# A change to a kernel

A Trainium2 kernel in Tile. Each change is traced through the code before it is run; then its result is given, and at the end why.

## The inputs

From the reference program:

~~~python
D_MODEL = 1024
BATCH = 1
SEQ = 4096
DEPTH = 1
MIX_WIDTH = D_MODEL
GLA_HEADS = 4
GLA_WIDTH = MIX_WIDTH // 2
GLA_DV = GLA_WIDTH // GLA_HEADS
GLA_DK = GLA_DV // 2
GLA_QK = GLA_HEADS * GLA_DK
GLA_GATE_RANK = 16
GLA_GATE_NORM = 16.0
GDN_HEADS = 4
GDN_WIDTH = MIX_WIDTH - GLA_WIDTH
GDN_DK = GDN_WIDTH // GDN_HEADS
GDN_DV = GDN_DK
CONV_WIDTH = 4
CHUNK = 64
LN_EPS = 1e-5
RMS_EPS = 1e-6
ALPHA = (2.0 * DEPTH) ** 0.25
BETA_INIT = (8.0 * DEPTH) ** -0.25
IN_SIZES = (
    GLA_QK,
    GLA_QK,
    GLA_WIDTH,
    GLA_GATE_RANK,
    GLA_WIDTH,
    3 * GDN_WIDTH,
    GDN_HEADS,
    GDN_HEADS,
    GDN_WIDTH,
)
IN_COLS = sum(IN_SIZES)
kernel_name = 'hymba_gla_gdn_deepnorm_adaln'
_first_inputs = setup_inputs
_narrow_inputs = setup_inputs
~~~

The reference program's inputs, by name, type and shape:

~~~text
x: float32 [1, 4096, 1024]
c: float32 [1, 1024]
w_ada: float32 [1, 1024, 3072]
b_ada: float32 [1, 3072]
w_in: float32 [1, 1024, 3608]
gla_w_gate_up: float32 [1, 16, 256]
gla_b_gate: float32 [1, 256]
gla_norm_w: float32 [1, 128]
gdn_conv_w: float32 [1, 4, 1536]
gdn_a_log: float32 [1, 4]
gdn_dt_bias: float32 [1, 4]
gdn_norm_w: float32 [1, 128]
w_out: float32 [1, 1024, 1024]
ln_w: float32 [1, 1024]
ln_b: float32 [1, 1024]
~~~

## The kernel

This version passes the check below. Parts that the changes do not touch are left out, as marked.

~~~python
import math
from contextlib import ExitStack
import numpy as np
import concourse.bass as bass
import concourse.bacc as _bacc
import concourse.tile as _tile
from concourse import mybir
from concourse.masks import make_identity
from concourse._compat import with_exitstack
from concourse.bass_utils import run_bass_kernel_spmd as _run
F32 = mybir.dt.float32
F32R = mybir.dt.float32r
AF = mybir.ActivationFunctionType
ALU = mybir.AluOpType
PSUM = bass.MemoryType.PSUM
DRAM = bass.MemoryType.DRAM
P = 128
D = 1024
KT = D // P
TB = 512
ALPHA = 2.0 ** 0.25
RMS_EPS = 1e-6
LN_EPS = 1e-5
@with_exitstack
def tile_hybrid(ctx, tc, xp, x, c, wada, bada, w_gla, w_vl, w_gdn, w_out, wup, bgate,
                gla_nw, convw, a_log, dt_bias, gdn_nw, ln_w, ln_b, out):
    nc = tc.nc
    T = out.shape[0]
    NB = T // TB
    NCH = T // P
    mul, add, sub = ALU.mult, ALU.add, ALU.subtract
    ysp = nc.dram_tensor("y_spill", (NB, 4, P, 2, TB), F32).ap()
    hsp = nc.dram_tensor("h_spill", (NB, KT, P, 2, TB), F32).ap()
    dsp = nc.dram_tensor("d_spill", (2, NB, 8 * P), F32).ap()
    wsp = nc.dram_tensor("w_spill", (2, 4, P, 2, D), F32).ap()
    lrsp = nc.dram_tensor("lr_spill", (NB, 80, TB), F32).ap()
    usp = nc.dram_tensor("u_spill", (2, NB, 4, 8, 32, 32), F32).ap()
    rsp = nc.dram_tensor("r_spill", (2, NB, 4, 8, 32, 32), F32).ap()
    const = ctx.enter_context(tc.tile_pool(name="const", bufs=1))
    wpool = ctx.enter_context(tc.tile_pool(name="wpool", bufs=8))
    lnp = ctx.enter_context(tc.tile_pool(name="lnp", bufs=2))
    hpool = ctx.enter_context(tc.tile_pool(name="hpool", bufs=9))
    xpool = ctx.enter_context(tc.tile_pool(name="xpool", bufs=3))
    banks = {}
    def share_banks(ph, n):
        banks["proj"] = ph.enter_context(tc.tile_pool(name="pproj", bufs=n, space=PSUM))
        banks["work"] = ph.enter_context(tc.tile_pool(name="pwork", bufs=8 - n, space=PSUM))
    def proj_psum():
        return banks["proj"].tile([P, TB], F32, name="pp", tag="pp")
    def work_psum():
        return banks["work"].tile([P, TB], F32, name="pw", tag="pw")
    def tt(out, a, b, op):
        nc.vector.tensor_tensor(out=out, in0=a, in1=b, op=op)
    def stt(out, a, s, b, op0, op1):
        nc.vector.scalar_tensor_tensor(out=out, in0=a, scalar=s, in1=b, op0=op0, op1=op1)
    last_table = [None]
    def keep_after(ins, other, reason):
        tc.add_manual_dep(ins.ins, other.ins.name,
                          mybir.DependencyInfo(mybir.DependencyClass.NoSync, mybir.DependencyReason.DATA),
                          reason=reason)
    def in_order(ins):
        if last_table[0] is not None:
            keep_after(ins, last_table[0], "table order")
        last_table[0] = ins
    last_mm, side_after = [None], [None]
    def pe(ins):
        if side_after[0] is not None:
            keep_after(ins, side_after[0], "woven order")
        else:
            last_mm[0] = ins
    def mm(out, lhsT, rhs, start, stop):
        pe(nc.tensor.matmul(out, lhsT=lhsT, rhs=rhs, start=start, stop=stop))
    def transpose(out, in_, identity):
        pe(nc.tensor.transpose(out, in_=in_, identity=identity))
    def act(out, in_, func, **kw):
        ins = nc.scalar.activation(out=out, in_=in_, func=func, **kw)
        if func in (AF.Exp, AF.Ln, AF.Silu):
            in_order(ins)
    def load_table():
        in_order(nc.scalar.preload_act_table_set("natural_log_exp_and_others"))
    def load_silu():
        in_order(nc.scalar.preload_act_table_set("silu_and_others"))
    def copy_a(out, in_):
        nc.scalar.copy(out=out, in_=in_)
    ident = const.tile([P, P], F32, name="ident")
    make_identity(nc, ident)
    onecol = const.tile([P, 1], F32, name="onecol")
    nc.gpsimd.memset(onecol, 1.0)
    zerocol = const.tile([P, 1], F32, name="zerocol")
    nc.gpsimd.memset(zerocol, 0.0)
    lnepscol = const.tile([P, 1], F32, name="lnepscol")
    nc.gpsimd.memset(lnepscol, LN_EPS)
    half, minus_half = (const.tile([P, 8], F32, name=n) for n in ("half", "minus_half"))
    nc.gpsimd.memset(half, 0.5)
    nc.gpsimd.memset(minus_half, -0.5)
    grow = const.tile([P, D], F32, name="grow")
    def load_const(ap, shape, name):
        t = const.tile(shape, F32, name=name)
        nc.sync.dma_start(out=t, in_=ap)
        return t
    bada_sb = load_const(bada, [P, 24], "bada_sb")
    modc = const.tile([P, 24], F32, name="modc")
    def mod_col(cb, wt, j, k):
        t = 8 * j + k
        mc = modc[:, t:t + 1]
        nc.vector.scalar_tensor_tensor(out=wt, in0=wt, scalar=1.0, in1=cb, op0=mul, op1=mul, accum_out=mc)
        stt(mc, mc, 0.0 if j == 0 else 1.0, bada_sb[:, t:t + 1], add, add)
    def load_small():
        return (load_const(bgate, [P, 2], "bgate_sb"),
                load_const(gla_nw, [P, 1], "gnw"), load_const(gdn_nw, [P, 1], "dnw"),
                load_const(convw, [P, 12, 4], "convw_sb"),
                load_const(a_log.to_broadcast([P, 4]), [P, 4], "alog_sb"),
                load_const(dt_bias.to_broadcast([P, 4]), [P, 4], "dtb_sb"))
    def prep_w(src, scale=None):
        raw = xpool.tile([P, 1024], F32, name="raw", tag="x")
        nc.sync.dma_start(out=raw, in_=src)
        w = wpool.tile([P, 2, 1024], F32R, name="w", tag="w")
        if scale is None:
            copy_a(w[:, 0], raw)
            tt(w[:, 1], raw, w[:, 0].bitcast(F32), sub)
        else:
            act(w[:, 0], raw, AF.Copy, scale=scale)
            stt(w[:, 1], raw, scale, w[:, 0].bitcast(F32), mul, sub)
        return w
    def raw_out(i):
        raw = xpool.tile([P, 1024], F32, name="wo_raw", tag="x")
        nc.sync.dma_start(out=raw, in_=w_out[i // 4, i % 4])
        return raw
    def keep_out(i, raw):
        raw3 = raw.rearrange("p (k n) -> p k n", k=2)
        tt(raw3, raw3, grow[:, (i // 4) * TB:(i // 4) * TB + TB].unsqueeze(1).to_broadcast([P, 2, TB]), mul)
        hi = xpool.tile([P, 1024], F32R, name="wo_hi", tag="x")
        copy_a(hi, raw)
        lo = xpool.tile([P, 1024], F32R, name="wo_lo", tag="x")
        tt(lo, raw, hi.bitcast(F32), sub)
        nc.sync.dma_start(out=wsp[i // 4, i % 4][:, 0], in_=hi.bitcast(F32))
        nc.sync.dma_start(out=wsp[i // 4, i % 4][:, 1], in_=lo.bitcast(F32))
    def load_out(hf, i):
        w = wpool.tile([P, 2, 1024], F32R, name="w", tag="w")
        nc.sync.dma_start(out=w.bitcast(F32), in_=wsp[hf, i])
        return w
    def pair(pool):
        return pool.tile([P, 2, TB], F32R, name="h", tag="h")
    def halves(pool):
        def room(k):
            t = pair(pool)
            return t[:, 0], t[:, 1]
        return room
    def split(src, room):
        hi, lo = room
        copy_a(hi, src)
        tt(lo, src, hi.bitcast(F32), sub)
        return hi, lo
    def mod_split(xt, k):
        j = k % 2
        nc.vector.tensor_scalar(out=xt[:, j], in0=xt[:, j], scalar1=modc[:, 8 + k:9 + k],
                                scalar2=modc[:, k:k + 1], op0=mul, op1=add)
        t = pair(hpool)
        return split(xt[:, j], (t[:, 0], t[:, 1])), t
    def keep_h(b, tiles):
        for k, t in enumerate(tiles):
            nc.sync.dma_start(out=hsp[b, k], in_=t.bitcast(F32))
    def make_h(b):
        h, tiles = [], []
        for kk in range(4):
            xt = xpool.tile([P, 2, TB], F32, name="xt", tag="x")
            nc.sync.dma_start(out=xt, in_=xp[b, kk])
            for j in range(2):
                parts, t = mod_split(xt, 2 * kk + j)
                h.append(parts)
                tiles.append(t)
        keep_h(b, tiles)
        return h
    def load_h(b):
        h = []
        for k in range(KT):
            t = pair(hpool)
            nc.sync.dma_start(out=t.bitcast(F32), in_=hsp[b, k])
            h.append((t[:, 0], t[:, 1]))
        return h
    def mm3(ps, lhs, rhs, first, last):
        mm(ps, lhsT=lhs[0], rhs=rhs[0], start=first, stop=False)
        mm(ps, lhsT=lhs[0], rhs=rhs[1], start=False, stop=False)
        mm(ps, lhsT=lhs[1], rhs=rhs[0], start=False, stop=last)
    def proj_k(ps, w, h, k):
        cs = slice(k * P, (k + 1) * P)
        mm3(ps, (w[:, 0, cs], w[:, 1, cs]), h[k], k == 0, k == KT - 1)
    def weave(side, main):
        busy = True
        last_mm[0] = None
        while True:
            side_after[0] = last_mm[0] if busy else None
            n = next(side, None)
            side_after[0] = None
# ... lines 195 to 198 left out
        for _ in main:
            pass
    def power(pool, x, e, name):
        y = pool.tile([P, 8], F32, name=name, tag=name)
        nc.gpsimd.tensor_tensor(out=y, in0=x, in1=e, op=ALU.pow)
        return y
    abt = const.tile([P, NCH, 8], F32, name="abt")
    NC2 = 2 * NCH
    def gtile(name, dt=F32):
        return const.tile([P, 2, NC2], dt, name=name)
    beta, dmid, dneg, ed, edl, een = (gtile(n) for n in ("beta", "dmid", "dneg", "ed", "edl", "een"))
    def gate_scalars():
        tmp4 = xpool.tile([P, 8, P], F32, name="tmp4", tag="x")
        mle = tmp4[:, 0]
        nc.gpsimd.memset(mle, 1.0)
        nc.gpsimd.affine_select(out=mle, in_=mle, compare_op=ALU.is_ge, fill=0.0, base=0,
                                pattern=[[1, P]], channel_multiplier=-1)
        def v4(x):
            return x.rearrange("p q (n h) -> p n q h", h=2)
        def tmp(i):
            return tmp4[:, i, 0:2 * NC2].rearrange("p (q n) -> p q n", q=2)
        a_ = tmp(1)
        dtb4 = dtb_sb.rearrange("p (q h) -> p q h", q=2)
        ab_a = abt[:, :, 0:4].rearrange("p n (q h) -> p n q h", q=2)
        ab_b = abt[:, :, 4:8].rearrange("p n (q h) -> p n q h", q=2)
        tt(v4(a_), ab_a, dtb4.unsqueeze(1).to_broadcast([P, NCH, 2, 2]), add)
        sp = tmp(2)
        load_table()
        act(sp, a_, AF.Abs)
        act(sp, sp, AF.Exp, scale=-1.0)
        act(sp, sp, AF.Ln, bias=onecol)
        stt(sp.rearrange("p q n -> p (q n)"), a_.rearrange("p q n -> p (q n)"), 0.0,
            sp.rearrange("p q n -> p (q n)"), ALU.max, add)
        nega = tmp4[:, 4, 0:4]
        act(nega, alog_sb, AF.Exp)
        nc.vector.tensor_scalar_mul(out=nega, in0=nega, scalar1=-1.0)
        g_ = tmp(3)
        tt(v4(g_), v4(sp), nega.rearrange("p (q h) -> p q h", q=2).unsqueeze(1).to_broadcast([P, NCH, 2, 2]), mul)
        nc.vector.tensor_copy(out=v4(beta), in_=ab_b)
        act(beta, beta, AF.Exp, scale=-1.0)
        nc.vector.tensor_scalar_add(out=beta, in0=beta, scalar1=1.0)
        nc.vector.reciprocal(out=beta, in_=beta)
        gf = g_.rearrange("p q n -> p (q n)")
        pd = work_psum()
        mm(pd[:, 0:2 * NC2], lhsT=mle, rhs=gf, start=True, stop=True)
        act(ed.rearrange("p q n -> p (q n)"), pd[:, 0:2 * NC2], AF.Exp)
        pl = work_psum()
        mm(pl[:, 0:2 * NC2], lhsT=onecol.to_broadcast([P, P]), rhs=gf, start=True, stop=True)
        act(edl.rearrange("p q n -> p (q n)"), pl[:, 0:2 * NC2], AF.Exp)
        mgt = tmp4[:, 6]
        nc.vector.tensor_scalar(out=mgt, in0=mle, scalar1=-1.0, scalar2=1.0, op0=mul, op1=add)
        pn = work_psum()
        mm(pn[:, 0:2 * NC2], lhsT=mgt, rhs=gf, start=True, stop=True)
        act(een.rearrange("p q n -> p (q n)"), pn[:, 0:2 * NC2], AF.Exp)
        nc.vector.tensor_scalar_add(out=mle[0:P // 2], in0=mle[0:P // 2], scalar1=-1.0)
        pm = work_psum()
        mm(pm[:, 0:2 * NC2], lhsT=mle, rhs=gf, start=True, stop=True)
        nc.vector.tensor_copy(out=dmid.rearrange("p q n -> p (q n)"), in_=pm[:, 0:2 * NC2])
        nc.vector.tensor_scalar_mul(out=dneg, in0=dmid, scalar1=-1.0)
        pt = work_psum()
        transpose(pt[:, 0:P], in_=dmid.rearrange("p q n -> p (q n)"), identity=ident)
        rows = tmp4[:, 5]
        copy_a(rows, pt[:, 0:P])
        nc.sync.dma_start(out=dsp.rearrange("t b (n c) -> (t b n) c", c=P), in_=rows)
    with ExitStack() as ph:
        share_banks(ph, 3)
        gp = ph.enter_context(tc.tile_pool(name="gla", bufs=1))
        gp2 = ph.enter_context(tc.tile_pool(name="gla2", bufs=2))
        cb = gp.tile([P, D], F32, name="cb")
        nc.sync.dma_start(out=cb, in_=c.to_broadcast([P, D]))
        m64 = gp.tile([P, 64], F32, name="m64")
        nc.gpsimd.memset(m64, 1.0)
        for r in range(2):
            rows = slice(64 * r, 64 * r + 64)
            nc.gpsimd.affine_select(out=m64[rows], in_=m64[rows], compare_op=ALU.is_ge, fill=0.0,
                                    base=0, pattern=[[1, 64]], channel_multiplier=-1)
        rmask = gp.tile([P, TB], F32, name="rmask")
        nc.gpsimd.memset(rmask, 1.0)
        nc.gpsimd.memset(rmask.rearrange("p (n c) -> p n c", c=64)[:, :, 0:1], 0.0)
        wvl = gp.tile([P, 2, KT, 280], F32R, name="wvl")
        def prep_wvl(i):
            raw = gp.tile([P, D], F32, name="raw", tag="o")[:, 0:560].rearrange("p (k n) -> p k n", k=2)
            nc.sync.dma_start(out=raw, in_=w_vl[:, 2 * i:2 * i + 2])
            copy_a(wvl[:, 0, 2 * i:2 * i + 2], raw)
            nc.gpsimd.tensor_tensor(out=wvl[:, 1, 2 * i:2 * i + 2], in0=raw,
                                    in1=wvl[:, 0, 2 * i:2 * i + 2].bitcast(F32), op=sub)
        w80 = gp.tile([80, 256], F32R, name="w80")
        lrt = gp.tile([P, 4, 80], F32R, name="lrt")
        nc.gpsimd.memset(lrt.bitcast(F32), 0.0)
        def prep_up():
            raw = xpool.tile([P, D], F32, name="raw", tag="x")[0:80, 0:256]
            nc.gpsimd.memset(raw, 0.0)
            for r in range(3):
                nc.sync.dma_start(out=raw[32 * r:32 * r + 16], in_=wup)
            nc.vector.tensor_copy(out=w80, in_=raw)
            tt(w80[32:64], raw[32:64], w80[32:64].bitcast(F32), sub)
        def v_out(t, b, VS, g, ps):
            copy_a(VS[0:64, g, 0, :], ps[0:64, 0:256])
            copy_a(VS[64:128, g, 1, :], ps[64:128, 0:256])
            if t == 0:
                lr2 = lrt[:, g, 0:64].rearrange("p (r c) -> p r c", r=2)[:, :, 0:16]
                nc.vector.tensor_copy(out=lr2, in_=ps[:, 256:272].unsqueeze(1).to_broadcast([P, 2, 16]))
                tt(lrt[:, g, 64:80], ps[:, 256:272], lrt[:, g, 0:16].bitcast(F32), sub)
                nc.vector.tensor_copy(out=abt[:, 4 * b + g, :], in_=ps[:, 272:280])
        def lr_rows(t, b):
            lr = gp.tile([80, TB], F32R, name="lr", tag="lr")
            if t == 0:
                pt = work_psum()
                for g in range(4):
                    transpose(pt[0:80, g * P:(g + 1) * P], in_=lrt[:, g].bitcast(F32), identity=ident)
                copy_a(lr, pt[0:80])
            else:
                raw = gp.tile([P, TB], F32, name="lr_raw", tag="la")[0:80]
                nc.sync.dma_start(out=raw, in_=lrsp[b])
                copy_a(lr, raw)
            return lr
        def decays(t, lr):
            z = work_psum()
            mm(z, lhsT=w80[:, t * P:(t + 1) * P], rhs=lr, start=True, stop=True)
            la = gp.tile([P, TB], F32, name="la", tag="la")
            act(la, z, AF.Abs, bias=bgate_sb[:, t:t + 1])
            mz = gp.tile([P, TB], F32, name="mz", tag="mz")
            nc.vector.tensor_scalar(out=mz, in0=z, scalar1=bgate_sb[:, t:t + 1], scalar2=0.0,
                                    op0=add, op1=ALU.min)
            load_table()
            act(la, la, AF.Exp, scale=-1.0)
            act(la, la, AF.Ln, bias=onecol)
            tt(mz, mz, la, sub)
            bc = gp.tile([P, TB], F32, name="bc", tag="bc")
            nc.vector.tensor_tensor_scan(out=bc, data0=rmask, data1=mz, initial=0.0, op0=mul, op1=add)
            bc3 = bc.rearrange("p (n c) -> p n c", c=64)
            e2 = gp.tile([P, 8, 64], F32, name="e2", tag="e2")
            tt(e2, bc3, bc3[:, :, 31:32].to_broadcast([P, 8, 64]), sub)
            e1 = gp.tile([P, 8, 64], F32, name="e1", tag="la")
            act(e1, e2, AF.Exp, scale=1.0 / 16)
            e3 = gp.tile([P, 4, 2, 64], F32, name="e3", tag="e3")
            act(e3.rearrange("p g r c -> p (g r c)"), bc, AF.Exp, scale=1.0 / 16)
            act(e2, e2, AF.Exp, scale=-1.0 / 16)
            e4 = gp.tile([P, 8, 64], F32, name="e4", tag="e4")
            tt(e4, bc3[:, :, 63:64].to_broadcast([P, 8, 64]), bc3, sub)
            act(e4, e4, AF.Exp, scale=1.0 / 16)
            return e1, e2, e3, e4
        def from_q(qp, W, e1, e3):
# ... lines 342 to 356 left out
        def scale_k(kp, e2, e4):
            tt(e2, kp.rearrange("p (n c) -> p n c", c=64), e2, mul)
            tt(e4, kp.rearrange("p (n c) -> p n c", c=64), e4, mul)
            return e2, e4
        def from_k(kt_, kh, qt, W):
            pas = [work_psum().rearrange("p (g c) -> p g c", g=8) for _ in range(2)]
            for g in range(4):
                for r in range(2):
# ... lines 365 to 368 left out
            khf = kh.rearrange("p n c -> p (n c)")
            pt = work_psum()
            for g in range(4):
                transpose(pt[:, g * P:(g + 1) * P], in_=khf[:, g * P:(g + 1) * P], identity=ident)
            pt4 = pt.rearrange("p (g h c) -> p g h c", g=4, h=2)
            copy_a(W[0:64, :, 0, :, 0:64], pt4[0:64])
            copy_a(W[64:128, :, 1, :, 64:128], pt4[64:128])
            mb = m64.unsqueeze(1).to_broadcast([P, 4, 64])
            for hh in range(2):
                tt(W[0:64, :, 0, hh, 64:128], pas[hh][0:64, 0:4], mb[0:64], mul)
                tt(W[64:128, :, 1, hh, 0:64], pas[hh][64:128, 0:4], mb[64:128], mul)
        def values(t, b, wv, h, VS):
            nw = 256 if t else 280
            vps = [proj_psum() for _ in range(2)]
            for k in range(KT):
                for j in range(2):
                    values_k(vps[j][:, 0:nw], wv, h, k, j)
                yield
            for j in range(2):
                v_out(t, b, VS, j, vps[j])
            for g in range(2, 4):
                ps = proj_psum()
                for k in range(KT):
                    values_k(ps[:, 0:nw], wv, h, k, g)
                    if k % 2:
                        yield
                v_out(t, b, VS, g, ps)
        def values_k(ps, wv, h, k, g):
            ts_ = slice(g * P, (g + 1) * P)
            mm3(ps, (h[k][0][:, ts_], h[k][1][:, ts_]), (wv(0, k), wv(1, k)), k == 0, k == KT - 1)
        def chunks(W, VS, VS_next, o, ss):
            for n in range(8):
                g, r = n // 2, n % 2
                pm = work_psum()
                for hh in range(2):
                    mm(pm[:, hh * P:(hh + 1) * P], lhsT=W[:, g, r, hh, :],
                                     rhs=VS[:, g, r, hh * P:(hh + 1) * P], start=True, stop=True)
                if r == 0:
                    nc.vector.tensor_copy(out=VS[0:64, g, 1, :], in_=pm[0:64, 0:256])
                    copy_a(o[64:128, g, :], pm[64:128, 0:256])
                else:
                    if g < 3:
                        nc.vector.tensor_copy(out=VS[64:128, g + 1, 0, :], in_=pm[64:128, 0:256])
                    elif VS_next is not None:
                        nc.vector.tensor_copy(out=VS_next[64:128, 0, 0, :], in_=pm[64:128, 0:256])
                    copy_a(o[0:64, g, :], pm[0:64, 0:256])
                    sq = gp2.tile([P, 2, P], F32, name="sq", tag="sq")
                    o2 = o[:, g].rearrange("p (h v) -> p h v", h=2)
                    nc.gpsimd.tensor_tensor(out=sq, in0=o2, in1=o2, op=mul)
                    nc.vector.tensor_reduce(out=ss[:, 2 * g:2 * g + 2], in_=sq, op=add, axis=mybir.AxisListType.X)
                yield 2
        def finish(b, t, o, ss, sg):
            o8 = o.rearrange("p g (h v) -> p (g h) v", h=2)
            nc.vector.tensor_scalar(out=ss, in0=ss, scalar1=1.0 / P, scalar2=RMS_EPS, op0=mul, op1=add)
            rs = power(gp2, ss, minus_half, "rs")
            tt(o8, o8, rs.unsqueeze(2).to_broadcast([P, 8, P]), mul)
            yield 10
            for hh in range(2):
                po = work_psum()
                for g in range(4):
                    transpose(po[:, g * P:(g + 1) * P], in_=o8[:, 2 * g + hh], identity=ident)
                yield 1
                po4 = po.rearrange("p (g r c) -> p g r c", g=4, r=2)
                sg4 = sg[:, hh].rearrange("p (g r c) -> p g r c", g=4, r=2)
                for r in range(2):
                    stt(sg4[:, :, r, :], po4[:, :, 1 - r, :], gnw, sg4[:, :, r, :], mul, mul)
            nc.sync.dma_start(out=ysp[b, t], in_=sg)
        def weights():
            v = [prep_w(w_gla[8 + s]) for s in range(2)]
            return (lambda p, k: v[k // 4][:, p, (k % 4) * 256:(k % 4) * 256 + 256], prep_w(w_gla[6], scale=0.125),
                    prep_w(w_gla[7]), [prep_w(w_gla[10 + s]) for s in range(2)])
        small = []
        def first_block():
            h, tiles, wt = [], [], {}
            ps = [proj_psum() for _ in range(3)] + [work_psum() for _ in range(8 - 3)]
            xt = None
            for k in range(KT):
                mt = gp2.tile([P, 2, D], F32, name="mt", tag=("W", "VS")[k % 2])
                nc.sync.dma_start(out=mt, in_=wada[0:16].rearrange("(j k) p d -> k p j d", j=2)[k])
                if k % 2 == 0:
                    xt = xpool.tile([P, 2, TB], F32, name="xt", tag="x")
                    nc.sync.dma_start(out=xt, in_=xp[0, k // 2])
                    prep_wvl(k // 2)
                for j in range(2):
                    mod_col(cb, mt[:, j], j, k)
                if k in (0, 1):
                    wt[2 + k] = prep_w(w_gla[4 + k])
                if k == 2:
                    wt[0] = prep_w(w_gla[0], scale=0.125)
                    small.extend(load_small())
                if k == 3:
                    wt[1] = prep_w(w_gla[1])
                    prep_up()
                parts, t = mod_split(xt, k)
                h.append(parts)
                tiles.append(t)
            keep_h(0, tiles)
            for k in range(KT):
                for g in range(4):
                    values_k(ps[g][:, 0:280], wvl0, h, k, g)
                for i in range(4):
                    proj_k(ps[4 + i], wt[i], h, k)
            return h, wt, ps
        def wvl0(p, k):
            return wvl[:, p, k]
        def last_gates():
            for k in range(KT):
                wt = xpool.tile([P, D], F32, name="wt", tag="x")
                nc.sync.dma_start(out=wt, in_=wada[16 + k])
                mod_col(cb, wt, 2, k)
            for hf in range(2):
                pg = work_psum()
                for k in range(4):
                    kk = 16 + 4 * hf + k
                    mm(pg[:, k * P:(k + 1) * P], lhsT=modc[:, kk:kk + 1].to_broadcast([P, P]),
                                     rhs=ident, start=True, stop=True)
                copy_a(grow[:, hf * TB:(hf + 1) * TB], pg)
        def block(t, b, h, W, VS, sg, first):
            ahead = (t, b) == (1, NB - 1)
            if ahead:
                ws.extend(prep_w(w_gdn[i]) for i in range(2))
            if first is None:
                yield from values(t, b, wv, h, VS)
                if ahead:
                    ws.extend(prep_w(w_gdn[i]) for i in range(2, 4))
            else:
                for g in range(4):
                    v_out(t, b, VS, g, first[g])
            lr = lr_rows(t, b)
            e1, e2, e3, e4 = decays(t, lr)
            load_silu()
            pq, pk = (proj_psum(), proj_psum()) if first is None else first[4:6]
            if first is None:
                for k in range(KT):
# ... lines 503 to 510 left out
            if t == 0:
                nc.sync.dma_start(out=lrsp[b], in_=lr.bitcast(F32))
            pg = [proj_psum() for _ in range(2)] if first is None else first[6:8]
            if first is None:
                for k in range(KT):
                    for hh in range(2):
                        proj_k(pg[hh], wg[hh], h, k)
                    if k == 2:
                        from_k(kt_, kh, qt, W)
                    yield
            else:
                from_k(kt_, kh, qt, W)
            for hh in range(2):
                act(sg[:, hh], pg[hh], AF.Silu)
        def before(st, VS):
            o = gp.tile([P, 4, 256], F32, name="o", tag="o")
            ss = gp2.tile([P, 8], F32, name="ss", tag="ss")
            yield 2
            yield from chunks(st["W"], st["VS"], VS, o, ss)
            yield from finish(st["b"], st["t"], o, ss, st["sg"])
        h, ws0, first = first_block()
        bgate_sb, gnw, dnw, convw_sb, alog_sb, dtb_sb = small
        wv, wq, wk, wg = wvl0, ws0[0], ws0[1], [ws0[2], ws0[3]]
        prev = None
        ws = []
        for it in range(2 * NB + 1):
            t, b = divmod(it, NB)
            new = it < 2 * NB
            if new:
                sg = gp2.tile([P, 2, TB], F32, name="sg", tag="sg")
                W = gp2.tile([P, 4, 2, 2, P], F32, name="W", tag="W")
                VS = gp2.tile([P, 4, 2, 256], F32, name="VS", tag="VS")
                if b == 0:
                    nc.gpsimd.memset(VS[64:128, 0, 0, :], 0.0)
            weave(before(prev, VS if b > 0 and new else None) if prev else iter(()),
                  block(t, b, h, W, VS, sg, first if it == 0 else None) if new else iter(()))
            if new:
                prev = dict(b=b, t=t, W=W, VS=VS, sg=sg)
                if it == 2:
                    last_gates()
                if it == NB:
                    gate_scalars()
                h = make_h(it + 1) if it + 1 < NB else load_h((it + 1) % NB)
                if it == NB - 1:
                    wv, wq, wk, wg = weights()
                elif it == 2 * NB - 1:
                    ws.extend(prep_w(w_gdn[i]) for i in range(4, 8))
    def load_y(b, room):
        y = []
        for kk in range(4):
            yt = xpool.tile([P, 2, TB], F32, name="yt", tag="x")
            nc.sync.dma_start(out=yt, in_=ysp[b, kk])
            y += [split(yt[:, j], room(2 * kk + j)) for j in range(2)]
        return y
    def load_ln(pool, rows):
        got = []
        for ap, tag in rows:
            w = pool.tile([P, D], F32, name=tag + "_ln", tag=tag)
            nc.sync.dma_start(out=w, in_=ap.to_broadcast([P, D]))
            got.append(w)
        return got
    def take(gen, n):
        for _ in range(n):
            if next(gen, gen) is gen:
                return
            yield
    def out_block(b, y, xres, lnw_sb, lnb_sb):
        for g in range(4):
            r0 = b * TB + g * P
            ts_ = slice(g * P, (g + 1) * P)
            xt = xres(g)
            nc.sync.dma_start(out=xt, in_=x[r0:r0 + P])
            st6 = lnp.tile([P, 2, 6], F32, name="st6", tag="st6")
            ps = [proj_psum() for _ in range(2)]
            order = [(hf, k) for hf in range(2) for k in range(KT)] if g < 3 or b == NB - 1 else \
                [(hf, k) for k in range(KT) for hf in range(2)]
            for hf, k in order:
# ... lines 588 to 590 left out
                if k == KT - 1:
                    xs = xt[:, hf * TB:(hf + 1) * TB]
                    stt(xs, xs, ALPHA, ps[hf], mul, add)
                    nc.vector.bn_stats(out=st6[:, hf], in_=xs)
                yield None
            mv = lnp.tile([P, 2], F32, name="mv", tag="mv")
            nc.vector.bn_aggr(out=mv, in_=st6)
            rl = lnp.tile([P, 1], F32, name="rl", tag="rl")
            act(rl, mv[:, 1:2], AF.Ln, bias=lnepscol)
            act(rl, rl, AF.Exp, scale=-0.5)
            for cs in [slice(0, D)] if r0 + P < T else [slice(0, TB), slice(TB, D)]:
                stt(xt[:, cs], xt[:, cs], mv[:, 0:1], lnw_sb[:, cs], sub, mul)
                stt(xt[:, cs], xt[:, cs], rl, lnb_sb[:, cs], mul, add)
                nc.sync.dma_start(out=out[r0:r0 + P, cs], in_=xt[:, cs])
    with ExitStack() as ph:
        share_banks(ph, 3)
        de = ph.enter_context(tc.tile_pool(name="gdne", bufs=2))
        kqp = ph.enter_context(tc.tile_pool(name="gdnkq", bufs=2))
        dp = ph.enter_context(tc.tile_pool(name="gdn", bufs=1))
        dp2 = ph.enter_context(tc.tile_pool(name="gdn2", bufs=2))
        Rt = dp.tile([P, 8, P], F32, name="Rt")
        nc.gpsimd.memset(Rt, 0.0)
        TP = dp.tile([P, 8, 64], F32, name="TP")
        nc.gpsimd.memset(TP, 0.0)
        T64, Pb = TP[0:64], TP
        halo = dp.tile([P, 6, 3], F32, name="halo")
        def conv(t, b, i, ps):
            u = de.tile([P, TB + 3], F32, name="u", tag="u")
            if b == 0:
                nc.gpsimd.memset(u[:, 0:3], 0.0)
            else:
                nc.gpsimd.tensor_copy(out=u[:, 0:3], in_=halo[:, i])
            copy_a(u[:, 3:], ps)
            nc.gpsimd.tensor_copy(out=halo[:, i], in_=u[:, TB:TB + 3])
            cw = convw_sb[:, (4, 0, 8)[i // 2] + 2 * t + i % 2]
            a = de.tile([P, TB], F32, name="cacc", tag="c2", bufs=3)
            act(a, ps, AF.Copy, scale=cw[:, 3:4])
            for j in (2, 1, 0):
                stt(a, u[:, j:j + TB], cw[:, j:j + 1], a, mul, add)
            return a
        def decay_tiles(t, b, E):
            c0 = 8 * b
            nc.sync.dma_start(out=E.rearrange("p n c -> p (n c)"), in_=dsp[t, b:b + 1].to_broadcast([P, 8 * P]))
            load_table()
            for cc in range(2):
                ns = slice(4 * cc, 4 * cc + 4)
                Ec = E[:, ns, :]
                nc.gpsimd.affine_select(out=Ec, in_=Ec, compare_op=ALU.is_ge, fill=-1e30, base=0,
                                        pattern=[[0, 4], [1, P]], channel_multiplier=-1)
                for n in range(4 * cc, 4 * cc + 4):
                    act(E[:, n], E[:, n], AF.Exp, bias=dneg[:, t, c0 + n:c0 + n + 1])
        def sumsq(KQ, which, name):
            acc = dp2.tile([P, 8], F32, name=name, tag=name, bufs=4)
            banks = []
            for cc in range(2):
                pk = work_psum()
                for j in range(4):
                    transpose(pk[:, j * P:(j + 1) * P], in_=KQ[j % 2][:, 2 * cc + j // 2, which, :],
                                        identity=ident)
                for j in range(4):
                    jk = dp.tile([P, P], F32, name="jk", tag="jk")
                    act(jk, pk[:, j * P:(j + 1) * P], AF.Square, accum_out=acc[:, 4 * cc + j:4 * cc + j + 1])
                banks.append(pk)
            nc.vector.tensor_scalar_add(out=acc, in0=acc, scalar1=RMS_EPS)
            return acc, banks
        def key_side(st):
            t, c0, KQ = st["t"], 8 * st["b"], st["KQ"]
            ssk, kps = sumsq(KQ, 0, "ssk")
            f_ = dp2.tile([P, 8], F32, name="f_", tag="f_")
            nc.vector.reciprocal(out=f_, in_=ssk)
            tt(f_, f_, beta[:, t, c0:c0 + 8], mul)
            fe = dp2.tile([P, 8], F32, name="fe", tag="fe")
            tt(fe, f_, een[:, t, c0:c0 + 8], mul)
            kdec = dp2.tile([P, 8, P], F32, name="kdec", tag="kdec")
# ... lines 665 to 670 left out
        def gram(st):
            t, b, KQ, E, f_ = (st[n] for n in ("t", "b", "KQ", "E", "f_"))
            AQ = dp2.tile([P, 8, 2, P], F32, name="AQ", tag="AQ")
            for ch in range(4):
                pg = work_psum()
                for hh in range(2):
                    mm(pg[:, hh * 256:(hh + 1) * 256], lhsT=KQ[hh][:, ch, 0, :],
# ... lines 678 to 683 left out
            for bl in range(4):
                bs = slice(32 * bl, 32 * bl + 32)
                nc.sync.dma_start(out=usp[t, b, bl].rearrange("n c i -> c n i"), in_=AQ[bs, :, 0, bs])
            U = dp.tile([P, 32, 32], F32, name="U", tag="EU")
            for rg in range(4):
                nc.sync.dma_start(out=U[32 * rg:32 * rg + 32], in_=usp[t, b].rearrange("bl n c i -> (bl n) c i"))
            R = dp.tile([P, 8, 32], F32, name="R", tag="R")
            for rg in range(4):
# ... lines 692 to 695 left out
            for c_ in range(31):
                mc, w_ = c_ // 4 + 1, 31 - c_
                tp = dp.tile([P, 8, 32], F32, name="tp", tag="tp")
# ... lines 699 to 701 left out
            for rg in range(4):
                nc.sync.dma_start(out=rsp[t, b, rg].rearrange("m q i -> q m i"), in_=R[32 * rg:32 * rg + 32])
            Rd = dp.tile([P, 8, 32], F32, name="Rd", tag="Rd")
            for bl in range(4):
                nc.sync.dma_start(out=Rd[32 * bl:32 * bl + 32],
                                  in_=rsp[t, b].rearrange("rg m (bl n) i -> bl m rg (n i)", bl=4)[bl])
            eq, _ = sumsq(KQ, 1, "ssq")
            nc.vector.tensor_scalar_mul(out=eq, in0=eq, scalar1=RMS_EPS * P)
            st.update(AQ=AQ, Rd=Rd, eq=eq)
            yield 4
        def inverse_head(st):
            Rd = st["Rd"]
            Td = dp.tile([P, 8, 32], F32, name="Td", tag="Td")
            nc.vector.transpose(out=Td.rearrange("p n i -> p (n i)"), in_=Rd.rearrange("p n i -> p (n i)"))
            for bl in range(4):
                bs = slice(32 * bl, 32 * bl + 32)
                nc.gpsimd.tensor_copy(out=Rt[bs, :, bs], in_=Rd[bs])
            for bl in range(2):
                bs = slice(32 * bl, 32 * bl + 32)
                copy_a(T64[bs, :, bs], Td[bs])
            st["Td"] = Td
        def inverse(st):
            AQ, Rd, Td = st["AQ"], st["Rd"], st["Td"]
            Pa = dp.tile([P, 8, 32], F32, name="Pa", tag="Pa")
            def bank():
                return work_psum().rearrange("p (n c) -> p n c", n=8)[:, :, 0:32]
            q = [slice(32 * i, 32 * i + 32) for i in range(4)]
            pp = [bank() for _ in range(2)]
# ... lines 730 to 733 left out
            for i in range(2):
                copy_a(Pa[q[2 * i + 1]], pp[i][q[2 * i + 1]])
            yield 2
            pr, pt = [bank() for _ in range(2)], bank()
            for j in range(8):
# ... lines 739 to 741 left out
                mm(pt[q[1], j], lhsT=Rd[q[1], j], rhs=Pa[q[1], j], start=True, stop=True)
            act(T64[q[1], :, q[0]], pt[q[1]], AF.Copy, scale=-1.0)
            for i in range(2):
                act(Rt[q[2 * i], :, q[2 * i + 1]], pr[i][q[2 * i]], AF.Copy, scale=-1.0)
            yield 2
            pp = work_psum().rearrange("p (n c) -> p n c", n=8)
            for j in range(8):
                mm(pp[64:128, j], lhsT=AQ[0:64, j, 0, 64:128], rhs=T64[:, j], start=True, stop=True)
            copy_a(Pb[64:128], pp[64:128])
            yield 2
            pr = work_psum().rearrange("p (n c) -> p n c", n=8)
            for j in range(8):
                mm(pr[0:64, j], lhsT=Pb[64:128, j], rhs=Rt[64:128, j, 64:128], start=True, stop=True)
            act(Rt[0:64, :, 64:128], pr[0:64], AF.Copy, scale=-1.0)
        def new_values(st):
            vT, s = st["vT"], st["s"]
            vp = st["vp"] = dp.tile([P, 8, P], F32, name="vp", tag="vp")
            for cc in range(2):
                pv = work_psum()
                for j in range(4):
                    ch = 2 * cc + j // 2
                    transpose(pv[:, j * P:(j + 1) * P], in_=vT[j % 2][:, ch * P:(ch + 1) * P], identity=ident)
                tt(vp[:, 4 * cc:4 * cc + 4, :], pv.rearrange("p (n c) -> p n c", c=P),
                   s[:, 4 * cc:4 * cc + 4].unsqueeze(2).to_broadcast([P, 4, P]), mul)
                yield 1
        def scan(st, ch):
            AQ, kdec, KQ, t, vp, ss = (st[n] for n in ("AQ", "kdec", "KQ", "t", "vp", "ss"))
            S = state[0]
            o = vp
            c0 = 8 * st["b"]
            js = [2 * ch, 2 * ch + 1]
            pk = work_psum()
            for hh, j in enumerate(js):
                mm(pk[:, hh * P:(hh + 1) * P], lhsT=KQ[hh][:, ch, 0, :], rhs=S[:, hh], start=True, stop=True)
            zr = dp.tile([P, 2, P], F32, name="zr", tag="zr")
            for hh, j in enumerate(js):
                stt(zr[:, hh], pk[:, hh * P:(hh + 1) * P], ed[:, t, c0 + j:c0 + j + 1], vp[:, j], mul, sub)
            yield 2
            pz = work_psum()
            for hh, j in enumerate(js):
                mm(pz[:, hh * P:(hh + 1) * P], lhsT=Rt[:, j], rhs=zr[:, hh], start=True, stop=True)
            z = dp.tile([P, 2, P], F32, name="z", tag="z")
            copy_a(z.rearrange("p h v -> p (h v)"), pz[:, 0:256])
            pq = work_psum()
            for hh, j in enumerate(js):
                mm(pq[:, hh * P:(hh + 1) * P], lhsT=KQ[hh][:, ch, 1, :], rhs=S[:, hh], start=True, stop=True)
            for hh, j in enumerate(js):
                act(o[:, j], pq[:, hh * P:(hh + 1) * P], AF.Copy, scale=ed[:, t, c0 + j:c0 + j + 1])
            yield 1
            pS = work_psum()
            for hh, j in enumerate(js):
                mm(pS[:, hh * P:(hh + 1) * P], lhsT=kdec[:, j], rhs=z[:, hh], start=True, stop=True)
            Sn = dp2.tile([P, 2, P], F32, name="S", tag="S")
# ... lines 795 to 801 left out
            for j in js:
                jk = dp.tile([P, P], F32, name="jk", tag="jk")
# ... lines 804 to 819 left out
        def zero_state():
            S = dp2.tile([P, 2, P], F32, name="S", tag="S")
            nc.gpsimd.memset(S, 0.0)
            return S
        def qk_products(st, h):
            for i in range(4):
                ps = proj_psum()
                for k in range(KT):
                    proj_k(ps, ws[i], h, k)
                    if (st["t"], st["b"], k) == (1, 0, 4):
                        ws[4 + i] = prep_w(w_gdn[12 + i])
                    yield
                a = conv(st["t"], st["b"], i, ps)
                act(st["KQ"][i % 2][:, :, i // 2, :], a.rearrange("p (n c) -> p n c", c=P), AF.Silu)
                st["there"] = i + 1
# ... lines 835 to 869 left out
        def second_half(new, last):
            if last is not None:
                last["ss"] = dp2.tile([P, 8], F32, name="ss", tag="ss")
            if new is not None:
                yield 5
                yield from gram(new)
            if last is not None:
                for ch in range(4):
                    yield from scan(last, ch)
        state = [None]
        sts = {}
        for it in range(2 * NB + 2):
            t, b = divmod(it, NB)
            new, last, done = None, sts.get(it - 1), sts.pop(it - 2, None)
            if it < 2 * NB:
                new = sts[it] = dict(t=t, b=b)
                new["KQ"] = [kqp.tile([P, 4, 2, P], F32, name="KQ", tag=f"KQ{j}") for j in range(2)]
                new["E"] = dp.tile([P, 8, P], F32, name="E", tag="EU")
            if last is not None and last["b"] == 0:
                state[0] = dp2.tile([P, 2, P], F32, name="S", tag="S")
                nc.gpsimd.memset(state[0], 0.0)
            if it == 2 * NB:
# ... lines 892 to 894 left out
                xr = dp2.tile([P, 2, D], F32, name="xr", tag="AQ")
                xr = [xr[:, 0], xr[:, 1]]
                def xres0(g):
                    if g in (1, 2):
                        return xr[g - 1]
                    return (dp2 if g else xpool).tile([P, D], F32, name="xr", tag="sg" if g else "x")
                late = out_block(0, y0, xres0, lnw_sb, lnb_sb)
            if it == 2 * NB + 1:
                def y1_room(k):
                    if k < 4:
                        got = kqp.tile([P, 2, TB], F32R, name="y1", tag=f"KQ{k % 2}")
                    elif k == 4:
                        got = dp2.tile([P, 4, TB], F32R, name="y1", tag="AQ")
# ... lines 908 to 911 left out
                    elif k == 6:
                        got = dp2.tile([P, 2, TB], F32R, name="y1", tag="kdec")
                    else:
                        return [dp.tile([P, TB], F32R, name="y1", tag=f"vT{j}") for j in range(2)]
# ... lines 916 to 925 left out
            if new:
                new["vT"] = [dp.tile([P, TB], F32, name="vT", tag=f"vT{j}") for j in range(2)]
                new["sg"] = dp2.tile([P, 2, TB], F32, name="sg", tag="sg")
# ... lines 929 to 934 left out
        xr = dp2.tile([P, 2, D], F32, name="xr", tag="AQ")
        xr = [xr[:, 0], xr[:, 1]]
        for n, _ in enumerate(out_block(1, y1, xres0, lnw_sb, lnb_sb)):
            if n == 16:
                y = load_y(2, halves(hpool))
    with ExitStack() as ph:
        share_banks(ph, 3)
        ypool = ph.enter_context(tc.tile_pool(name="ypool", bufs=8))
        fp = ph.enter_context(tc.tile_pool(name="fin", bufs=1))
        fp2 = ph.enter_context(tc.tile_pool(name="fin2", bufs=3))
        lnw_sb, lnb_sb = load_ln(fp, [(ln_w, "lnw"), (ln_b, "lnb")])
        def xres(g):
            return fp2.tile([P, D], F32, name="xres", tag="xres")
# ... lines 948 to 951 left out
def _layout(inputs):
    f = {k: np.asarray(v) for k, v in inputs.items()}
    x = f["x"][0]
    T = x.shape[0]
    NB = T // TB
    xp = np.ascontiguousarray(x.reshape(NB, TB, 4, 2, P).transpose(0, 2, 4, 3, 1))
# ... lines 958 to 962 left out
    def cols(name, i):
        a = sizes[name][0] + i * P
        return w_in[:, a:a + P].reshape(KT, P, P).transpose(1, 0, 2).reshape(P, 1024)
# ... lines 966 to 987 left out
def kernel(**inputs):
    arrays = _layout(inputs)
    T = arrays[1][1].shape[0]
    nc = _bacc.Bacc("TRN2", target_bir_lowering=False, num_devices=1)
    aps = [nc.dram_tensor(n, a.shape, mybir.dt.from_np(a.dtype), kind="ExternalInput").ap() for n, a in arrays]
    out = nc.dram_tensor("out_0_dram", (T, D), F32, kind="ExternalOutput").ap()
    with _tile.TileContext(nc) as tc:
        tile_hybrid(tc, *aps, out)
    nc.finalize() if not nc.is_finalized() else None
    r = _run(nc, [{n: a for n, a in arrays}], core_ids=[0])
    return np.asarray(r.results[0]["out_0_dram"]).reshape(1, T, D)
~~~

## The check

Each version is built for the chip and then run in the instruction-level simulator with its race detector on. The run must end, and the outputs must be finite and agree with the reference within bounds. A version can fail by a data race, a semaphore race, a deadlock, NaN or inf, wrong values, a read of memory that it has not written, or a refusal by the build. The simulator fills memory that was never written with NaN and refuses most reads of bytes that still belong to an earlier tile. Tile gives a tile its slot at its first write; tiles of one tag take their slots in the order in which the code first writes them, while other ready work may be reordered; a deadlock over slots is found when the kernel is built.

## Change 1, to the kernel above

~~~diff
--- before.py
+++ after.py
@@ -153,18 +153,20 @@
         return hi, lo
     def mod_split(xt, k):
         j = k % 2
-        nc.vector.tensor_scalar(out=xt[:, j], in0=xt[:, j], scalar1=modc[:, 8 + k:9 + k],
-                                scalar2=modc[:, k:k + 1], op0=mul, op1=add)
+        act(xt[:, j], xt[:, j], AF.Identity, scale=modc[:, 8 + k:9 + k], bias=modc[:, k:k + 1])
         t = pair(hpool)
         return split(xt[:, j], (t[:, 0], t[:, 1])), t
     def keep_h(b, tiles):
         for k, t in enumerate(tiles):
             nc.sync.dma_start(out=hsp[b, k], in_=t.bitcast(F32))
-    def make_h(b):
+    def load_x(b, kk):
+        xt = xpool.tile([P, 2, TB], F32, name="xt", tag="x")
+        nc.sync.dma_start(out=xt, in_=xp[b, kk])
+        return xt
+    def make_h(b, ahead=()):
         h, tiles = [], []
         for kk in range(4):
-            xt = xpool.tile([P, 2, TB], F32, name="xt", tag="x")
-            nc.sync.dma_start(out=xt, in_=xp[b, kk])
+            xt = ahead[kk] if kk < len(ahead) else load_x(b, kk)
             for j in range(2):
                 parts, t = mod_split(xt, 2 * kk + j)
                 h.append(parts)
@@ -261,7 +263,7 @@
         copy_a(rows, pt[:, 0:P])
         nc.sync.dma_start(out=dsp.rearrange("t b (n c) -> (t b n) c", c=P), in_=rows)
     with ExitStack() as ph:
-        share_banks(ph, 3)
+        share_banks(ph, 4)
         gp = ph.enter_context(tc.tile_pool(name="gla", bufs=1))
         gp2 = ph.enter_context(tc.tile_pool(name="gla2", bufs=2))
         cb = gp.tile([P, D], F32, name="cb")
@@ -308,9 +310,7 @@
                     transpose(pt[0:80, g * P:(g + 1) * P], in_=lrt[:, g].bitcast(F32), identity=ident)
                 copy_a(lr, pt[0:80])
             else:
-                raw = gp.tile([P, TB], F32, name="lr_raw", tag="la")[0:80]
-                nc.sync.dma_start(out=raw, in_=lrsp[b])
-                copy_a(lr, raw)
+                nc.sync.dma_start(out=lr.bitcast(F32), in_=lrsp[b])
             return lr
         def decays(t, lr):
             z = work_psum()
@@ -396,7 +396,7 @@
         def values_k(ps, wv, h, k, g):
             ts_ = slice(g * P, (g + 1) * P)
             mm3(ps, (h[k][0][:, ts_], h[k][1][:, ts_]), (wv(0, k), wv(1, k)), k == 0, k == KT - 1)
-        def chunks(W, VS, VS_next, o, ss):
+        def chunks(W, VS, VS_next, o, ss, steps):
             for n in range(8):
                 g, r = n // 2, n % 2
                 pm = work_psum()
@@ -416,7 +416,7 @@
                     o2 = o[:, g].rearrange("p (h v) -> p h v", h=2)
                     nc.gpsimd.tensor_tensor(out=sq, in0=o2, in1=o2, op=mul)
                     nc.vector.tensor_reduce(out=ss[:, 2 * g:2 * g + 2], in_=sq, op=add, axis=mybir.AxisListType.X)
-                yield 2
+                yield steps
         def finish(b, t, o, ss, sg):
             o8 = o.rearrange("p g (h v) -> p (g h) v", h=2)
             nc.vector.tensor_scalar(out=ss, in0=ss, scalar1=1.0 / P, scalar2=RMS_EPS, op0=mul, op1=add)
@@ -437,10 +437,10 @@
             v = [prep_w(w_gla[8 + s]) for s in range(2)]
             return (lambda p, k: v[k // 4][:, p, (k % 4) * 256:(k % 4) * 256 + 256], prep_w(w_gla[6], scale=0.125),
                     prep_w(w_gla[7]), [prep_w(w_gla[10 + s]) for s in range(2)])
-        small = []
+        small, x_next = [], []
         def first_block():
             h, tiles, wt = [], [], {}
-            ps = [proj_psum() for _ in range(3)] + [work_psum() for _ in range(8 - 3)]
+            ps = [proj_psum() for _ in range(4)] + [work_psum() for _ in range(4)]
             xt = None
             for k in range(KT):
                 mt = gp2.tile([P, 2, D], F32, name="mt", tag=("W", "VS")[k % 2])
@@ -462,6 +462,7 @@
                 parts, t = mod_split(xt, k)
                 h.append(parts)
                 tiles.append(t)
+            x_next.extend(load_x(1, kk) for kk in range(2))
             keep_h(0, tiles)
             for k in range(KT):
                 for g in range(4):
@@ -526,7 +527,7 @@
             o = gp.tile([P, 4, 256], F32, name="o", tag="o")
             ss = gp2.tile([P, 8], F32, name="ss", tag="ss")
             yield 2
-            yield from chunks(st["W"], st["VS"], VS, o, ss)
+            yield from chunks(st["W"], st["VS"], VS, o, ss, 2 if st["t"] else 3)
             yield from finish(st["b"], st["t"], o, ss, st["sg"])
         h, ws0, first = first_block()
         bgate_sb, gnw, dnw, convw_sb, alog_sb, dtb_sb = small
@@ -550,7 +551,7 @@
                     last_gates()
                 if it == NB:
                     gate_scalars()
-                h = make_h(it + 1) if it + 1 < NB else load_h((it + 1) % NB)
+                h = make_h(it + 1, x_next if it == 0 else ()) if it + 1 < NB else load_h((it + 1) % NB)
                 if it == NB - 1:
                     wv, wq, wk, wg = weights()
                 elif it == 2 * NB - 1:
~~~

### Trace

1. The diff, in order.
- `mod_split`: the VectorE `tensor_scalar` on `xt[:, j]` becomes a ScalarE Identity activation, in place, with `[P, 1]` scale and bias columns of `modc`.
- `load_x` / `make_h(b, ahead)`: the load of an `xt` tile (tag "x", 3 slots) is split out, and tiles loaded beforehand may be handed in.
- First phase: `share_banks(ph, 4)`, so "pp" goes from 3 to 4 banks and "pw" from 5 to 4.
- `lr_rows`, t = 1: a DMA writes `lr.bitcast(F32)` directly; the `lr_raw` tile (tag "la") and its copy go.
- `chunks`: yields `steps` in place of 2; `before` passes 3 for t = 0 and 2 for t = 1.
- `first_block`: `ps` is 4 "pp" tiles followed by 4 "pw" tiles, formerly 3 and 5; `x_next` gets two tiles of block 1.
- Main loop: `make_h(it + 1, x_next if it == 0 else ())`.

2. The Identity activation. ScalarE computes `func(scale * in + bias)`, as the Trainium skill's ScalarE page states, with per-partition pointer operands allowed; `modc[:, 8 + k:9 + k]` and `modc[:, k:k + 1]` are `[P, 1]` fp32. Is `modc` written before it is read? In trip k, `for j in range(2): mod_col(cb, mt[:, j], j, k)` writes columns k and 8+k, with the +1.0 added for j = 1, before `mod_split(xt, k)`. The value is x·(1+scale)+shift as before. Identity is outside the `in_order` list, and that same page puts identity in every table set as filler, so it needs no ordering against Exp or Silu. In-place reading and writing covers exactly the same elements. This hunk keeps its values.

3. `x_next`. First trip: `load_x(1, 0)` and `load_x(1, 1)` come after the k loop, when the `xt` of kk = 3 still has its last `mod_split` reads; those reads do not need the new tiles. Two of the three "x" slots then stay held until `make_h(1, x_next)`. Does anything between take a tag "x" tile? Block (0, 0) calls `prep_w` only under `ahead = (t, b) == (1, NB - 1)`, which is false at it = 0, and `last_gates` runs at it == 2. In `make_h`, kk = 0 and 1 use `ahead[kk]`, kk = 2 and 3 call `load_x`. The block and half indices match `xp[b, kk]` for b = 1. No conflict arises here.

4. The `lr` reload. `lrsp[b]` is `[80, TB]` fp32 and `lr` is `[80, TB]` F32R, both 4 bytes. Who writes it? At t = 0, `nc.sync.dma_start(out=lrsp[b], in_=lr.bitcast(F32))` stores the F32R bytes already made by `copy_a(lr, pt[0:80])`, so the removed copy would have rounded values already rounded. The bytes that arrive are the same F32R form that `load_h` brings in through its own `t.bitcast(F32)`. The store at t = 0 and the load at t = 1 are a write and a read of one DRAM range, whose dependency Tile tracks. With `raw` gone, tag "la" keeps `la` then `e1`, with `la` read last by `tt(mz, mz, la, sub)` before `e1` is written.

5. `steps`. For t = 0 the side generator asks for 3 main steps after each of 8 chunks, 24 in place of 16. Part of `weave` is left out, so its pacing cannot be followed; the number changes interleaving, and no printed index depends on it.

6. The bank split in bytes: each `[P, TB]` fp32 tile is 512 × 4 = 2048 bytes, one bank; 4 + 4 = 8 banks, the whole PSUM. The build has room. The question is whether four work banks suffice on the first trip.

7. Slots on the first trip, new code. `ps[0..3]` take all four "pp" banks, `ps[4..7]` all four "pw" banks. Their first writes are `values_k(ps[g][:, 0:280], ...)` for g = 0..3 and `proj_k(ps[4 + i], wt[i], h, k)` for i = 0..3, both in trip k = 0. By the end of `first_block` the work pool has no free slot.

8. Next, it = 0 has `prev = None`, so the side is `iter(())` and only `block` runs, with `first = ps`. `v_out(t, b, VS, g, first[g])` for g = 0..3 reads `ps[0..3]` and releases four "pp" banks; none is a "pw" bank. Then `lr_rows(0, 0)` does `pt = work_psum()` and transposes into it. Its tag is "pw", its slot is due at that first write, and the four holders are first[4] to first[7].

9. Can one of those four be released before `pt` is written? Each is released only after its last reader.
- `pg = first[6:8]`: the reader is `act(sg[:, hh], pg[hh], AF.Silu)`. `act` sends Silu through `in_order`, which makes it follow `last_table[0]`. The chain before it is `load_table()`, Exp, Ln and the Exps of `decays`, then `load_silu()`. Those need `la`, made from `z`, whose matmul has `rhs=lr`; and `lr` is `copy_a(lr, pt[0:80])`. So the Silu stands behind `pt`.
- `pk = first[5]`: `scale_k(kp, e2, e4)` multiplies it by `e2` and by `e4`, both results of `decays`; behind `pt` as well.
- `pq = first[4]`: it goes to `from_q(qp, W, e1, e3)`. The body of `from_q` and the part of `block` that calls it are left out, so whether it could be emptied without the decays is not printed. The signature passes `e1` and `e3`, both behind `pt`, and the place is after `decays` and `load_silu()`.

10. Could reordering help? Other ready work may move, but three of the holders are tied to `pt` by printed dependencies, and the fourth by its operands as far as they show. The "pp" banks that stand free are another pool under another tag, and `pt` cannot use them.

11. The same count for the old split: 3 "pp" and 5 "pw" banks, so `ps[3]` was a "pw" tile. `v_out(..., 3, first[3])` released it, and `pt` took that bank; after `copy_a(lr, pt[0:80])` the bank was free again for `z` in `decays`. That one spare work bank is exactly what the new split moves to "pp", where nothing on this path asks for it.

12. The remaining place with fewer work banks is `from_k`, which takes two `pas` and one `pt`. With `pq` and `pk` gone and `pg` still held there are 2 free banks, but `pas` can be read by the `m64` products and `pg` by Silu, neither needing this later `pt`. No firm cycle is visible there, and the first trip does not get that far. The later phases call `share_banks(ph, 3)` unchanged.

13. Weighing: the activation, the early `x` loads and the direct `lr` load close. The wait in steps 8 and 9 is a circle: `pt` waits for a work bank, the work banks wait for readers that need `lr`, and `lr` is copied from `pt`. It is met in block (0, 0), before any output row, and does not depend on timing. The only unprinted escape is an early emptying of `pq` in `from_q`. The forecast is that the build will find this slot deadlock.

Verdict before the run: it deadlocks (chance of passing: 6 in 100).

### Result

The version deadlocked.

~~~text
DeadlockException: Deadlock detected!
Tile pw_501 (needed by I-502, InstMatmult from kernel.py::74) is waiting for a slot of tag 'pw' (without tag= or offset=, a tile's tag is its name) of pool 'pwork' (bufs=4); all of that tag's slots are held by pw_125, pw_126, pw_127, pw_128.
Tile pp_803 (needed by I-805, InstMatmult from kernel.py::72) is waiting for a slot of tag 'pp' (without tag= or offset=, a tile's tag is its name) of pool 'pproj' (bufs=4); all of that tag's slots are held by pp_622, pp_623, pp_700, pp_738.
Tile xt_1016 (needed by I-1017, InstDMACopy from kernel.py::164) is waiting for a slot of tag 'x' of pool 'xpool' (bufs=3); all of that tag's slots are held by xt_1006, xt_986, xt_996.
Tile h_993 (needed by I-994, InstTensorCopy from kernel.py::84) is waiting for a slot of tag 'h' (without tag= or offset=, a tile's tag is its name) of pool 'hpool' (bufs=9); all of that tag's slots are held by h_574, h_578, h_582, h_586, h_592, h_596, h_602, h_606, h_989.
If the tiles on a line above must be live at the same time, raise bufs= for their tag or give some of them another tag.
  line 995, in kernel: with _tile.TileContext(nc) as tc:
~~~

## Trying a fix

Steps 7 to 9 found it: pw_501 is `pt` of `lr_rows(0, 0)`, and holders pw_125 to pw_128 are `first[4]` to `first[7]`. The repair must free work banks at `v_out`; giving the values "pw" and the projections "pp" does so, keeping the 4/4 split.

~~~diff
--- before.py
+++ after.py
@@ -441,5 +441,5 @@
         def first_block():
             h, tiles, wt = [], [], {}
-            ps = [proj_psum() for _ in range(4)] + [work_psum() for _ in range(4)]
+            ps = [work_psum() for _ in range(4)] + [proj_psum() for _ in range(4)]
             xt = None
             for k in range(KT):
~~~

`v_out` empties four "pw" banks without needing `pt`, so `pt`, `z` and the three tiles of `from_k` find room. `first[4:8]` then sit in "pp", as `pq`, `pk` and `pg` do in later blocks. The message's pp, xt and h lines fit as results of the first wait. The risk is a later shortage: one `po` plus the three `from_k` tiles make exactly four, and left-out lines may ask for more. Chance of passing: 88 in 100.

The patched version passed the check.

The run confirms that giving the values "pw" and the projections "pp" closes the deadlock; it was not run on a chip. It cures the fault for the check and adds no order beyond the slots. The 4 and 4 split and every other hunk stay, none of them tested alone. The try is too strict in saying that the repair must free work banks at `v_out`: moving `pt` and `z` of the first block to "pp" would also take their wait off the full "pw" tag, but that run was not made.

## Why change 1 failed

A tile gets its slot at its first write, and a slot is freed only after its tile's last use, so a tag whose slots are all held, each by a tile with a reader that needs the next tile of that tag, cannot move on. Under the old 3 and 5 split, `ps[3]` was a work tile that `v_out` emptied without needing `pt`; that one bank then served `pt` and, after it, `z`.

On a chip. The build stops while the instructions are being ordered, so no program exists and nothing reaches a chip.

The trace in hindsight. The forecast was right. Steps 7, 8 and 9 decided it, on the printed ties of `first[6:8]` and on the likely use of `first[4]` and `first[5]`. Step 10 overstates one tie: the call that hands `first[5]` to `scale_k` is among the left-out lines, so two holders, not three, are tied to `pt` wholly in print. For the same reason step 13 is wrong to call `from_q` the only unprinted escape. The message settles both doubts, since all four work banks are still held. Steps 5 and 12 leaned on left-out parts of `weave` and `from_k`; the patched version keeps the new `steps` and the 4 and 4 split, so neither stops it. Step 12's count, with `pg` in work banks, does not arise there, since `pg` is then in "pp", and stays untested. Step 12 is also wrong to call `from_k` the remaining place with fewer work banks: `chunks`, `finish`, `last_gates` and `gate_scalars` take "pw" tiles from the same four.

To carry over. When a change alters how many slots a tag has or which tiles hold them, list, where each new tile of that tag is first written, the tiles that may still hold its slots. If no slot is free, check that at least one holder can be released by readers none of which depends on the new tile.
